# A change to a kernel

A Trainium2 kernel in raw Bass. Each change is traced through the code before it is run; then its result is given, and at the end why.

## The inputs

From the reference program:

~~~python
D_MODEL = 1024
BATCH = 1
SEQ = 256
DEPTH = 2
N_A_LAYERS = DEPTH // 2
N_B_LAYERS = DEPTH - N_A_LAYERS
D_FF = 2816
CHUNK = 128
GMLP_HALF = 2 * D_MODEL
GMLP_GROUPS = 16
GMLP_GROUP_DIM = GMLP_HALF // GMLP_GROUPS
N_HEADS = 8
QK_NOPE = 128
QK_ROPE = 64
V_DIM = 128
KV_RANK = 256
Q_RANK = 512
Q_BLOCK = 128
ROPE_THETA = 10000.0
RMS_EPS = 1e-6
LN_EPS = 1e-5
NEG_INF = -1e30
DEPTH_2 = 1
RET_HEADS = 4
RET_DK = 64
RET_DV = 128
RET_QK = RET_HEADS * RET_DK
RET_V = RET_HEADS * RET_DV
FOX_HEADS = 8
FOX_DH = 64
FOX_W = FOX_HEADS * FOX_DH
D_FF_2 = -(-8 * D_MODEL // (3 * 256)) * 256
ROPE_BASE = 10000.0
EPS = 1e-6
IN_SIZES = (RET_QK, RET_QK, RET_V, RET_V, FOX_W, FOX_W, FOX_W, FOX_HEADS, D_MODEL, D_MODEL)
IN_COLS = sum(IN_SIZES)
_drawn_inputs = setup_inputs
def setup_inputs(seed=0):
    out = dict(first_inputs(seed))
    for name, value in second_inputs(seed + 1).items():
        if name != "x":
            out[name + "_2"] = value
    return out
def setup_inputs(seed=0):
    import zlib
    import numpy as np
    out = dict(_drawn_inputs(seed))
    spreads = {}
    factors = {'ffn_post_g': 3.545,
     'mix_pre_g': 2.775,
     'gmlp_ln_g': 6.568,
     'gmlp_ln_b': 6.641,
     'gmlp_b_s': 4.179,
     'kv_norm_g': 4.416,
     'kv_a_norm_g': 4.601,
     'mla_q_norm_g': 8.0,
     'g_mix_2': 6.411,
     'g_ret_norm_2': 8.0,
     'g_fox_q_2': 8.0,
     'g_fox_k_2': 8.0,
     'g_ffn_2': 7.154}
    for name, (base, spread) in spreads.items():
        noise = np.random.default_rng([zlib.crc32(name.encode()), seed]).standard_normal(out[name].shape)
        drawn = base * np.exp(spread * noise) if base else spread * noise
        out[name] = __import__('jax').numpy.asarray(drawn.astype(out[name].dtype))
    for name, factor in factors.items():
        out[name] = (out[name] * factor).astype(out[name].dtype)
    return out
~~~

## The kernel

This version passes the check below. Parts that the changes do not touch are left out, as marked.

~~~python
from contextlib import ExitStack
import math
import numpy as np
import concourse.bass as bass
from concourse import mybir
ALU = mybir.AluOpType
ACT = mybir.ActivationFunctionType
AX_X = mybir.AxisListType.X
F32 = mybir.dt.float32
F32R = mybir.dt.float32r
I32 = mybir.dt.int32
P = 128
# ... lines 13 to 51 left out
    both = np.stack([tiled(gate), tiled(up)], axis=5)
# ... lines 53 to 65 left out
def build(nc, a, out):
    S, D = a["x"].shape[1:]
# ... lines 68 to 75 left out
    R_KV = a["w_ukv"].shape[0]
    R_Q = a["mla_w_uq"].shape[1]
    ROPE = a["w_dkv"].shape[1] - R_KV
# ... lines 79 to 91 left out
    with ctx:
# ... lines 93 to 119 left out
        ps = ctx.enter_context(nc.psum_tensor("ps", [P, 8, BANK], F32))
# ... lines 121 to 199 left out
        def pre(k, t):
            root(f"pre_{k}{t}", 1.0 / D, RMS_EPS)
        def post(k, t, by):
            root(f"post_{k}{t}", 1.0, RMS_EPS / by ** 2, signals=2, halves=2)
            square_scale[f"post_{k}{t}"] = 1.0 / math.sqrt(D) / by
        def after_ffn(k, following):
            post(k, 0, 0.5); post(k, 1, 0.5); pre(following, 0); pre(following, 1)
        def after_rows(k, following):
            post(k, 0, 1.0); post(k, 1, 1.0); pre(following, 0); pre(following, 1)
        pre("ffn00", 0); pre("ffn00", 1)
        after_ffn("ffn00", "mix0")
        root("ln", 1.0, LN_EPS, n=TT)
        after_rows("mix0", "ffn01")
        after_ffn("ffn01", "kv")
        root("kva", 1.0 / R_KV, RMS_EPS, n=TT)
        after_ffn("ffn10", "mix1")
        root("q0", 1.0 / R_Q, RMS_EPS); root("q1", 1.0 / R_Q, RMS_EPS)
        after_rows("mix1", "ffn11")
        after_ffn("ffn11", "mix2")
# ... lines 219 to 221 left out
        pre("ffn2", 0); pre("ffn2", 1)
# ... lines 223 to 229 left out
            return sem("root_ready"), root_number[name]
# ... lines 231 to 255 left out
        def _(sp):
# ... lines 257 to 277 left out
            def ffn_rest(tiles, w_down, between=(), following=None, second=None):
# ... lines 279 to 286 left out
                ahead, behind = [n - 1 for n in use[:4]], [n - 1 for n in use[4:]]
                parts = len(between) + 1
                for part in range(parts):
                    with sp.Fori(1 + part * (NF - 2) // parts, 1 + (part + 1) * (NF - 2) // parts) as j:
                        for s in range(4):
                            gate_up(s, j + ahead[s], tiles, j + 1)
# ... lines 293 to 457 left out
                                        ALU.pow).then_inc(sem("root_ready"), 1)
        @block.scalar
        def _(act):
# ... lines 461 to 487 left out
            def gated_tile(t, pre, bank=4):
                nc.scalar.activation(hid[:, t, :], ps[:, bank + t, 0:FT], ACT.Silu, scale=st(f"r_{pre}{t}")
                                     ).then_inc(sem("silu_done"), 1)
            def tile0():
                act.wait_ge(sem("tile0_done"), count("tile0_done"))
            def ffn_first(name, pre):
                more = following(name)
                act.wait_ge(*rooted(pre + "0"))
                tile0()
                gated_tile(0, pre)
                for s in range(3):
                    more(s)
                act.wait_ge(*rooted(pre + "1"))
                act.wait_ge(slot_used[3], use[3])
                gated_tile(1, pre)
                more(3)
            def ffn_rest(name, pre, then=None, amid=None, opened=None):
# ... lines 505 to 520 left out
                    act.wait_ge(sem("hid_turned"), j + (turned + 1 - early))
                    nc.scalar.copy(hthi[:].rearrange("p c n -> p (c n)"), hid_turned).then_inc(sem("ht_high"), 1)
                def turned_tile(t):
                    act.wait_ge(sem("hid_full"), b + early + 1 + t)
                    cut = slice(t * P, (t + 1) * P)
                    if t == 0:
                        nc.scalar.copy(hthi[:, :, cut], ps[:, 6, 0:2 * P].rearrange("p (c n) -> p c n", c=2)
                                       ).then_inc(sem("ht_high"), 1)
                    for f in range(2 * t):
                        act.wait_ge(*latest(4 + f))
                        nc.scalar.copy(hthi[:, f, cut], ps[:, 6 + f, 0:P]).then_inc(sem("ht_high"), 1)
                def tile(j, last=turned_hidden, ahead=3):
                    for s in range(ahead):
                        high(s, j + base[s], name)
                    act.wait_ge(slot_used[3], j + base[3])
                    for t in range(TT):
                        gated_tile(t, pre)
                    for s in range(ahead, 4):
                        high(s, j + base[s], name)
                    if last is turned_hidden:
                        place_blocks(j)
                        act.wait_ge(slot_used[5], j + base[5])
                        turned_hidden(j)
                    for s in (4, 5):
                        high(s, j + base[s])
                    if last is first_hidden:
                        first_hidden(j)
                if early:
                    first_hidden()
                else:
                    place_blocks(0)
                    turned_hidden(0)
                if opened:
                    opened()
                if amid:
                    tile(1, first_hidden, 1)
                    tile(2)
                    amid()
                with act.Fori(3 if amid else 1, NF - 1) as j:
                    tile(j)
                for s in range(SLOTS):
                    use[s] += NF - 2
                n = count("ffns")
                xraw = extra(n - 1)
                for f in range(2):
                    act.wait_ge(sem(f"end_in{f}"), 16 * n)
                    nc.scalar.copy(xhi[:, f, :], xraw[:, f, :]).then_inc(sem("x_high"), 1)
                tile0()
                gated_tile(0, pre)
                turned_tile(0)
                last = slot_used[3], use[3]
                if then:
                    for s in range(2):
                        then(s)
                act.wait_ge(*last)
                gated_tile(1, pre)
                count("hid_full", early + 2)
                count("hid_turned", NF - 1 - early)
                if not then:
                    turned_tile(1)
                    return None
                then(2)
                return lambda: turned_tile(1), lambda: then(3)
            def latest(s):
                return slot_used[s], use[s]
            def squares(src, name, t, part):
                if sum_before[name]:
                    act.wait_ge(sem("sum_ready"), sum_before[name])
                nc.scalar.activation(sq_out[:, 0:src.shape[-1]] if part is None
                                     else sq_out[:, part * BANK:(part + 1) * BANK], src, ACT.Square,
                                     scale=square_scale.get(name, 1.0), accum_out=st("s_" + name)[:, part or 0:(part or 0) + 1]).then_inc(sem("sum_ready"), 1)
            def acc_squares(name, t, half):
                if half == 0:
                    act.wait_ge(sem("acc_half"), count("acc_half"))
                squares(ps[:, 2 * t + half, :], f"{name}{t}", t, half)
            def h_squares(name, t):
                count("h_new", 2)
                act.wait_ge(sem("h_new"), seen["h_new"])
                squares(h[:, t, :], f"{name}{t}", t, None)
            def flip_high(t, bank, at=0):
# ... lines 601 to 607 stand in the diff
                for later in rest:
                    later()
                acc_squares(post, 1, 0)
                flip_high(0, 6)
                flip_high(0, 7, 4)
                act.wait_ge(sem("down_done"), count("down_done"))
                acc_squares(post, 1, 1)
# ... lines 615 to 620 stand in the diff
                then(1)
                if not post:
                    count("tile0_done")
                else:
                    acc_squares(post, 0, 0)
                    tile0()
                    acc_squares(post, 0, 1)
                then(2)
                then(3)
                flip_high(0, 6)
                if post:
                    acc_squares(post, 1, 0)
                flip_high(0, 7, 4)
                if post:
                    act.wait_ge(*done)
                    acc_squares(post, 1, 1)
                h_squares(pre, 0)
                nc.scalar.activation(st("table"), half_neg[:, 0:1], ACT.Silu)
                flip_high(1, 6)
                flip_high(1, 7, 4)
                h_squares(pre, 1)
            def wide(pairs, gain, root, func, dst, then, opening, between=None):
                base = list(use)
                def tile(i, par, more, first=False):
                    def evacuate(t):
                        return nc.scalar.activation(dst(t, i * 1024 + par * BANK), ps[:, 4 + 2 * par + t, :], func,
                                                    scale=st(f"r_{root}{t}"))
                    if first:
                        act.wait_ge(*rooted(root + "0"))
                        tile0()
                        evacuate(0)
                    for s in range(3):
                        more(s)
                    if first:
                        act.wait_ge(*rooted(root + "1"))
                    act.wait_ge(slot_used[3], i * 2 + (base[3] + par))
                    for t in range(1 if first else 0, TT):
                        ins = evacuate(t)
                    ins.then_inc(sem("wide_read"), 1)
                    more(3)
                def more(i, par):
                    return lambda s: high(s, i * 2 + (base[s] + par), gain)
                tile(0, 0, more(0, 0), opening)
                tile(0, 1, more(0, 1))
                if between:
                    between()
                if pairs > 2:
                    with act.Fori(1, pairs - 1) as i:
                        for par in range(2):
                            tile(i, par, more(i, par))
                tile(pairs - 1, 0, more(pairs - 1, 0))
                for s in range(4):
                    use[s] += 2 * pairs - 1
                tile(pairs - 1, 1, then)
            act.dma_start(gcol[:, 0:row], a["gain_cols"]).then_inc(sem("gcol_in"), 16)
            act.wait_ge(sem("pool_own"), 1)
            nc.scalar.activation(st("table"), half_neg[:, 0:1], ACT.Silu)
            k = gain_col["ffn00"]
            for s in range(4):
                for c, done in enumerate((sem("chunk_high"), hi_done[s])):
                    act.wait_ge(sem(f"chunk_in{2 * s + c}"), 16)
                    nc.scalar.copy(kthi[:, 2 * s + c, :], xt[:, 2 * s + c, :]).then_inc(sem("xt_high"), 1)
                    if s == c == 0:
                        act.wait_ge(sem("gcol_in"), 16)
                    cut = slice(c * BANK, (c + 1) * BANK)
                    nc.scalar.activation(whi[:, s, cut], first_raw[:, 2 * s + c, :], ACT.Copy, scale=gcol[:, k + 2 * s + c:k + 2 * s + c + 1]
                                         ).then_inc(done, 1)
                take(s)
            def x_squares(t):
                act.wait_ge(sem(f"x_in{t}"), 16)
                squares(h[:, t, :], f"pre_ffn00{t}", t, None)
            first_done, more = latest(3), following("ffn00")
            more(0)
            x_squares(0)
            more(1)
            x_squares(1)
            more(2)
            act.wait_ge(*rooted("pre_ffn000"))
            tile0()
            gated_tile(0, "pre_ffn00", 2)
            act.wait_ge(*rooted("pre_ffn001"))
            act.wait_ge(*first_done)
            gated_tile(1, "pre_ffn00", 2)
            more(3)
            highs([4])
            row5 = take(5)
            def rotations():
                act.wait_ge(sem("ang_ready"), 2)
                nc.scalar.activation(rcos[:], turns, ACT.Sin)
                nc.scalar.activation(rsin[:], red, ACT.Sin).then_inc(sem("rope_ready"), 1)
            rest = ffn_rest("ffn00", "pre_ffn00", following("mix0"), rotations, lambda: high(5, row5))
            after_ffn("post_ffn00", "pre_mix0", rest)
            wide(4, "mix0", "pre_mix0", ACT.Gelu_apprx_tanh, lambda t, c: vu[:, t, bass.ds(c, BANK)], following(), True)
            for r in range(GROUPS // 2):
                act.wait_ge(sem("flip_full"), count("flip_full"))
                nc.scalar.copy(kthi[:, 2 * r:2 * r + 2, :].rearrange("p c n -> p (c n)"), ps[:, 6 + r % 2, :]
                               ).then_inc(sem("flip_high"), 1)
                if r < 2:
                    highs([4 + r])
                if r >= 2 and r < 7:
                    highs(W_OUT[2 * r + 2:2 * r + 4])
            done = latest(W_OUT[-1])
            after_rows("post_mix0", "pre_ffn01", done, following("ffn01"))
# ... lines 724 to 730 stand in the diff
            def ckv_out(t):
# ... lines 732 to 741 stand in the diff
            more(3)
            ukv_high(0)
            ukv_high(1)
            gate_up_done = latest(3)
            act.wait_ge(sem("flip_full"), count("flip_full"))
            nc.scalar.copy(kthi[:, 8:10, :].rearrange("p c n -> p (c n)"), ps[:, 6, :]).then_inc(sem("flip_high"), 1)
            act.wait_ge(sem("krt_full"), 1)
            for e in range(2):
                own = slice(64 * e, 64 * e + 64)
                nc.scalar.copy(krt2[own, e, :], ps[own, 7, 0:S]).then_inc(sem("krt_ready"), 1)
            more(0)
            more(1)
            act.wait_ge(*gate_up_done)
            for t in range(TT):
                gated_tile(t, "pre_kv")
            def keys_out(half):
                for b in range(2):
                    act.wait_ge(sem("knt_full"), 2 * half + b + 1)
                    nc.scalar.copy(knt[:, 4 * half + 2 * b:4 * half + 2 * b + 2, :].rearrange("p c n -> p (c n)"),
                                   ps[:, KEY_BANK[half] + b, :]).then_inc(sem("knt_ready"), 1)
            more(2)
            keys_out(0)
            more(3)
            ukv_high(2)
            ukv_high(3)
            keys_out(1)
            highs([4, 5])
            rest = ffn_rest("ffn10", "pre_kv", following("mix1"))
            after_ffn("post_ffn10", "pre_mix1", rest)
            def uq_high(i):
                high(UQ[i], take(UQ[i]), width=768, each=gain_col["q"] + i % 4)
            def q_out(t):
                act.wait_ge(*rooted(f"pre_mix1{t}"))
                nc.scalar.activation(qlat[:, t, :], ps[:, 4 + t, :], ACT.Copy,
                                     scale=st(f"r_pre_mix1{t}")).then_inc(sem("qlat_ready"), 1)
            def q_squares(t):
                act.wait_ge(sem("qlat_ready"), t + 1)
                squares(qlat[:, t, :], f"q{t}", t, None)
            dq_done = latest(DQ[-1])
            tile0()
            q_out(0)
            uq_high(0)
            uq_high(1)
            q_squares(0)
            uq_high(2)
            uq_high(3)
            flip_high(0, 6)
            act.wait_ge(*dq_done)
            q_out(1)
            flip_high(1, 7)
            q_squares(1)
            uq_high(4)
            uq_high(5)
            def queries_out(half, b):
                if b == 0:
                    act.wait_ge(sem("qnope_full"), half + 1)
                else:
                    act.wait_ge(slot_used[UQ[4 * half + 3]], q_uses[half])
                nc.scalar.copy(qnt[:, 4 * half + 2 * b:4 * half + 2 * b + 2, :].rearrange("p c n -> p (c n)"),
                               ps[:, NOPE_BANK[half][b], :]).then_inc(sem("qnt_ready"), 1)
            q_uses = [use[UQ[3]], use[UQ[7]] + 1]
            queries_out(0, 0)
            nc.scalar.activation(st("table"), half_neg[:, 0:1], ACT.Exp)
            def queries_turned(r):
                act.wait_ge(sem("qrt_full"), r + 1)
                nc.scalar.copy(qrt[:, 2 * r:2 * r + 2, :].rearrange("p c n -> p (c n)"), ps[:, 0, :]
                               ).then_inc(sem("qrt_ready"), 1)
            queries_turned(0)
            queries_out(0, 1)
            uq_high(6)
            uq_high(7)
            def exponentials(kind, scale_of, probs, turned_probs, sums_of, after=None):
                for i in range(H + 1):
                    if i < H:
                        act.wait_ge(sem(kind + "_max_ready"), i + 1)
                        for t in range(TT):
                            blk = probs[:, i % 3, 0:P] if t == 0 else probs[:, i % 3, P:3 * P]
                            ins = nc.scalar.activation(blk, blk, ACT.Exp, bias=st(f"{kind}_nmax{i}", TT)[:, t:t + 1],
                                                       scale=scale_of(t), accum_out=sums_of(i, t))
                        ins.then_inc(sem(kind + "_exp_done"), 1)
# ... lines 822 to 850 left out
            rest = ffn_rest("ffn11", "pre_ffn11", following("mix2"))
            after_ffn("post_ffn11", "pre_mix2", rest)
# ... lines 853 to 869 left out
            tile0()
# ... lines 871 to 1001 left out
        def _(dve):
# ... lines 1003 to 1038 left out
            def gated_tile(t, pre, n, bank=4):
                dve.wait_ge(sem("silu_done"), n)
                nc.vector.scalar_tensor_tensor(out=hid[:, t, :], in0=ps[:, bank + t, FT:2 * FT], scalar=st(f"r_{pre}{t}"),
# ... lines 1042 to 1056 left out
            def ffn_first(name, pre):
                more = following(name)
                count("tile0_done")
                gated_tile(0, pre, count("silu_done"))
                for s in range(3):
                    more(s)
                gated_tile(1, pre, count("silu_done"))
# ... lines 1064 to 1067 left out
            def ffn_rest(name, pre, then=None, amid=None, opened=None):
# ... lines 1069 to 1089 left out
                def tile(j, turned=turned_hidden, ahead=3):
                    for s in range(ahead):
                        low(s, j + base[s], name)
                    for t in range(TT):
                        gated_tile(t, pre, j * 2 + (b + t + 1))
                    if turned is turned_hidden:
                        hid_turn(j * 2 + (b + 2))
                    for s in range(ahead, 4):
# ... lines 1098 to 1126 left out
                gated_tile(0, pre, count("silu_done"))
# ... lines 1128 to 1131 left out
                gated_tile(1, pre, count("silu_done"))
# ... lines 1133 to 1142 left out
            def acc_gained(post, k, t, half):
                dve.wait_ge(*sums(f"{post}{t}", half + 1))
# ... lines 1145 to 1155 left out
            def tile0():
                dve.wait_ge(sem("tile0_done"), count("tile0_done"))
# ... lines 1158 to 1167 left out
            def after_ffn(post, k, rest):
                count("tile0_done")
                acc_gained(post, k, 0, 0)
                acc_gained(post, k, 0, 1)
                renew(post, 0, (0,))
                rest[0]()
                renew(post, 0, (1,))
                rest[1]()
                flip_low(0, 6)
                flip_low(0, 7, 4)
                acc_gained(post, k, 1, 0)
                acc_gained(post, k, 1, 1)
                renew(post, 1)
                flip_low(1, 6)
                flip_low(1, 7, 4)
            def after_rows(post, k, done, then):
                def renewed(t):
                    if post:
                        renew(post, t)
# ... lines 1187 to 1193 left out
                if post:
                    count("tile0_done")
                    acc_gained(post, k, 0, 0)
                    acc_gained(post, k, 0, 1)
                else:
                    tile0()
# ... lines 1200 to 1204 left out
                if post:
                    acc_gained(post, k, 1, 0)
                    acc_gained(post, k, 1, 1)
# ... lines 1208 to 1292 left out
            rest = ffn_rest("ffn00", "pre_ffn00", following("mix0"), angles, lambda: low(5, row5))
            after_ffn("post_ffn00", 0, rest)
# ... lines 1295 to 1349 left out
            rest = ffn_rest("ffn01", "pre_ffn01", following("kv", R_KV + ROPE))
            after_ffn("post_ffn01", 2, rest)
# ... lines 1352 to 1359 left out
            dve.wait_ge(sem("ckv_ready"), TT)
# ... lines 1361 to 1384 left out
            for t in range(TT):
                gated_tile(t, "pre_kv", count("silu_done"))
# ... lines 1387 to 1394 left out
            rest = ffn_rest("ffn10", "pre_kv", following("mix1"))
            after_ffn("post_ffn10", 3, rest)
# ... lines 1397 to 1474 left out
            rest = ffn_rest("ffn11", "pre_ffn11", following("mix2"))
            after_ffn("post_ffn11", 5, rest)
# ... lines 1477 to 1642 left out
            for t in range(TT):
                zf = z[:, t, Z_AF:Z_AF + D]
                if t == 0:
                    tile0()
# ... lines 1647 to 2336 left out
~~~

## The check

Each version is built for the chip and then run in the instruction-level simulator with its race detector on. The run must end, and the outputs must be finite and agree with the reference within bounds. A version can fail by a data race, a semaphore race, a deadlock, NaN or inf, wrong values, a read of memory that it has not written, or a refusal by the build. The simulator fills memory that was never written with NaN and refuses most reads of bytes that still belong to an earlier tile.

## Change 1, to the kernel above

~~~diff
--- before.py
+++ after.py
@@ -601,7 +601,7 @@
                 act.wait_ge(sem("flip_full"), count("flip_full"))
                 nc.scalar.copy(kthi[:, at:at + 4, t * P:(t + 1) * P], ps[:, bank, :].rearrange("p (c n) -> p c n", c=4)
                                ).then_inc(sem("flip_high"), 1)
-            def after_ffn(post, pre, rest):
+            def after_ffn(post, pre, rest, ahead=None):
                 acc_squares(post, 0, 0)
                 tile0()
                 acc_squares(post, 0, 1)
@@ -615,6 +615,8 @@
                 h_squares(pre, 0)
                 flip_high(1, 6)
                 flip_high(1, 7, 4)
+                if ahead:
+                    ahead()
                 h_squares(pre, 1)
             def after_rows(post, pre, done, then):
                 then(0)
@@ -724,7 +726,6 @@
             ffn_first("ffn01", "pre_ffn01")
             highs([4, 5])
             rest = ffn_rest("ffn01", "pre_ffn01", following("kv", R_KV + ROPE))
-            after_ffn("post_ffn01", "pre_kv", rest)
             more = following("ffn10")
             def ukv_high(i):
                 high(UKV[i], take(UKV[i]), width=UNIT, each=gain_col["kva"] + i % 2)
@@ -732,10 +733,13 @@
                 act.wait_ge(*rooted(f"pre_kv{t}"))
                 nc.scalar.activation(ckv[:, t, :], ps[:, t, 0:R_KV + ROPE], ACT.Copy,
                                      scale=st(f"r_pre_kv{t}")).then_inc(sem("ckv_ready"), 1)
+            def first_tokens():
+                tile0()
+                ckv_out(0)
+                more(0)
+            after_ffn("post_ffn01", "pre_kv", rest, first_tokens)
             ckv_done = latest(DKV[-1])
-            tile0()
-            ckv_out(0)
-            for s in range(3):
+            for s in (1, 2):
                 more(s)
             act.wait_ge(*ckv_done)
             ckv_out(1)
~~~

### Trace

1. The hunks in order:
 - `after_ffn` on the scalar engine gains `ahead=None`.
 - It calls `ahead()` between `flip_high(1, 7, 4)` and `h_squares(pre, 1)`. Touched: the order of `sum_ready`, `sq_out`, and whatever `ahead` does.
 - The call `after_ffn("post_ffn01", "pre_kv", rest)` leaves its place, so `more = following("ffn10")` and the `def`s now come before it.
 - `first_tokens` holds `tile0()`, `ckv_out(0)`, `more(0)`: `tile0_done`, `root_ready`, bank 0, `ckv[:, 0, :]`, weight slot 0. The call returns with it as `ahead`; `ckv_done = latest(DKV[-1])` comes after, and the loop is `for s in (1, 2)`.

2. Which instructions really move? Old ACT tail: flip_high(1,6), flip_high(1,7,4), squares of h tile 1, tile0, ckv_out(0), more(0), more(1), more(2), wait `ckv_done`, ckv_out(1). New tail: flip_high(1,6), flip_high(1,7,4), tile0, ckv_out(0), more(0), squares of h tile 1, more(1), more(2), wait, ckv_out(1). Only the second squares instruction moves, past three groups. No instruction is lost: slots 0, 1, 2, 3 are still each prepared once.

3. Counters kept at build time. `count("tile0_done")` is called first by `after_ffn`'s own `tile0()`, then by the one in `first_tokens`, the same sequence as before. `count("h_new", 2)` is called for tile 0, then tile 1, and `tile0` touches another name. `flip_full` counts are taken before `ahead()`. All wait values are unchanged.

4. Does calling `following("ffn10")` before `rest` has run freeze a wrong slot count? `rest` ends with `then(3)`, which takes slot 3 for kv, and it now runs after the `following` call. If `following` took use numbers at the call, slot 3 would be numbered wrongly. However, `ffn_rest("ffn01", "pre_ffn01", following("kv", R_KV + ROPE))` evaluates its `following` as an argument, before `use[s] += NF - 2` inside `ffn_rest`, and `then(s)` is called after. Thus the use must be read when `more(s)` is called. Likewise `ffn_first` calls `more = following(name)` and later waits `act.wait_ge(slot_used[3], use[3])` for the earlier use before `more(3)`; an eager take would break that wait. The early call is harmless.

5. Is `ckv_done` still the kv use now that `more(0)` has bumped slot 0? It depends on `DKV[-1]`, whose definition is left out. Were it 0, the wait would ask for ffn10's use of slot 0 before ACT has prepared slot 3 or released bank 1. The printed order speaks for slot 3: kv is prepared by `then(0)`, `then(1)`, `then(2)`, `then(3)`, and the code prepares slots 0 to 2 before `act.wait_ge(*ckv_done)` and slot 3 only after `ckv_out(1)`. `ffn_first` has the same shape with slot 3 named outright. Slot 3's count is not altered by `more(0)`, and `then(3)` has run inside `after_ffn` by then.

6. Can ACT hang at `rooted("pre_kv0")`, with `h_squares("pre_kv", 1)` now behind it? Declaration order from `after_ffn("ffn01", "kv")` is post 0 (two signals), post 1 (two signals), pre_kv0, pre_kv1. ACT squares come as post 0 halves, post 1 halves, pre_kv0, then pre_kv1. With base B, pre_kv0 is B+5 and pre_kv1 B+6. The root of pre_kv0 therefore needs B+5, which ACT has issued before `ahead()`. Root numbers follow the same order, so pre_kv0's number does not need pre_kv1's. No cycle here.

7. Can ACT hang at `tile0()`? The kv matmuls consume flipped h, not its sum of squares: the factor `r_pre_kv0` enters their result only as `scale=` in `ckv_out`. High flips of both tiles are copied before `ahead()`. On VectorE, `after_ffn` runs `renew(post, 1)`, `flip_low(1, 6)`, `flip_low(1, 7, 4)`, with waits on post sums and on the high flips; both were issued earlier on ACT. All four kv slots are prepared on both engines by `ffn_rest` and `rest`. Nothing printed in this path waits for `sum_ready` B+6.

8. Can ACT hang in `more(0)`? Rewriting `whi` slot 0 needs kv's release of slot 0, which comes with tile 1's matmuls. Those need the tile 1 flips, high ones before `ahead()` and low ones from step 7, and bank 1 free. Bank 1 held the post accumulator of tile 0, half 1 (`2 * t + half`), read by `acc_squares(post, 0, 1)` and by VectorE's `acc_gained(post, k, 0, 1)` earlier. The raw load of slot 0 depends on kv's halves having been made, done by `then(0)`. The SP lines for it are left out; no printed link ties them to the moved square.

9. Memory. `ckv_out(0)` reads bank 0 columns 0 to 319 after `tile0_done`, as before. It writes `ckv[:, 0, :]`. Formerly a wait on `h_new` for tile 1 stood ahead of it; is any ordering lost? `flip_high(1, ...)` waits on `flip_full` for transposes of the renewed h tile 1, so the renewal still precedes. Operand legality is unchanged: ScalarE reads PSUM and writes SBUF.

10. The delayed square itself reads `h[:, 1, :]` and writes `sq_out` and `s_pre_kv1`. It still waits `sum_ready` at `sum_before` and `h_new`, so its predecessor's write of `sq_out` is complete; h tile 1 is next renewed at ffn10's end. Its semaphore increment still comes sixth, by the same engine, so `sum_ready` keeps one order. `ckv_out(1)` waits `rooted("pre_kv1")`, issued behind the square, so that wait can be met. An alias of `sq_out` with `ckv` cannot be checked, the allocations being left out.

11. Weighing: the change is a reorder on one queue, and each wait that moved ahead is fed by work issued before it. The riskiest new element is ACT blocking in `more(0)` with pre_kv1's square unissued; it closes because the kv matmuls take unscaled h and the tile 1 flips precede `ahead()`. The remaining doubt is `DKV[-1]` and unseen aliasing. The forecast is a pass.

Verdict before the run: it passes the check (chance of passing: 86 in 100).

### Result

The version passed the check. It also gave the right result on a Trainium2 chip.

## Why change 1 passed

A near version failed with a data race:

~~~text
PsumBankConflict: PSUM bank conflict (core 0): Activation READ(ps) and the earlier PE WRITE(ps) both use PSUM bank 1, partitions 0-31, and nothing orders them: the earlier instruction is PE instruction #2334 and engine Activation is only synchronized with PE instructions through #2328.
Prior Instruction I-6030 :  PE Matmult out=[dt.float32@ps_set+512:[[4096, 128], [1, 320]]] in=[dt.float32r@whi_set+3584:[[6144, 128], [1, 320]], dt.float32r@ktlo_set+1920:[[4096, 128], [1, 128]]] start_tensor_calc=False stop_tensor_calc=True tile_size=(128, 128) tile_position=(0, 0)  update:S[slot_used3]++1
[cut]
~~~

From that version to this one:

~~~diff
--- before.py
+++ after.py
@@ -734,5 +734,4 @@
                 nc.scalar.activation(ckv[:, t, :], ps[:, t, 0:R_KV + ROPE], ACT.Copy,
                                      scale=st(f"r_pre_kv{t}")).then_inc(sem("ckv_ready"), 1)
-            ckv_done = latest(DKV[-1])
             def first_tokens():
                 tile0()
@@ -740,4 +739,5 @@
                 more(0)
             after_ffn("post_ffn01", "pre_kv", rest, first_tokens)
+            ckv_done = latest(DKV[-1])
             for s in (1, 2):
                 more(s)
~~~

The easiest place to break is the wait before `ckv_out(1)`. `latest(s)` returns `slot_used[s], use[s]` as `use[s]` stands when called. The last kv preparation, `then(3)`, is the second function returned by `ffn_rest`; it now runs inside the moved `after_ffn`. This version calls `ckv_done = latest(DKV[-1])` after that call, so the wait covers kv's own use. `more(0)` does not disturb it, since it takes slot 0 and the message shows that kv's last matmul signals `slot_used3`.

The near version called `latest` before `after_ffn`, with `then(3)` still to run. Its wait could then only name an earlier use of slot 3. The message fits: PE #2334 writes 320 columns at `ps_set+512`, which is bank 1, and signals `slot_used3`, while Activation is synchronized with PE only through #2328. The Activation read is likely `ckv_out(1)`, reading `ps[:, t, 0:R_KV + ROPE]` with t = 1; the message names it only as a read of `ps`.

The deciding rule, that the count is fixed when `latest` is called, comes from the code. That an unordered TensorE write and ScalarE read of one bank and quadrant is an error comes from the Trainium skill's PSUM page and from the message. Before the change, `after_ffn` already stood ahead of `latest`, which protected the wait.

The trace in hindsight. The forecast was right. Step 5 decided it: it noted that `then(3)` has run inside `after_ffn` before `latest` is called, and that `more(0)` leaves slot 3's count alone. Step 5 inferred slot 3 for `DKV[-1]` from printed order, its definition being left out; the message's `slot_used3` confirms it. Step 4 inferred from the calls in `ffn_rest` and `ffn_first` that `following` takes slots late, the body of `following` being left out. Step 8 rested on left-out SP lines and step 10 left an alias of `sq_out` with `ckv` open. The simulator pass shows no hang and no reported race there, and the chip's result was right. The closing step put the main risk on `more(0)`, while the near version broke at the `ckv_done` wait.

To carry over. When a build-time call that takes weight slots is moved past others, check that each captured wait value such as `latest(...)` is still read after the `take` it must cover and before any later take of the same slot.
